# A change to a kernel

A Trainium2 kernel in raw Bass. Each change is traced through the code before it is run; then its result is given, and at the end why.

## The inputs

From the reference program:

~~~python
D_MODEL = 1024
BATCH = 1
SEQ = 256
DEPTH = 2
CHUNK = 64
Q_BLOCK = 128
HEAD_DIM = 64
N_HEADS_FOX = 6
N_HEADS_SB = 5
N_HEADS_DSA = 5
W_FOX = N_HEADS_FOX * HEAD_DIM
W_SB = N_HEADS_SB * HEAD_DIM
W_DSA = N_HEADS_DSA * HEAD_DIM
KV_LATENT = 128
N_IDX_HEADS = 4
IDX_DIM = 64
TOPK_MAX = 256
ROPE_THETA = 500000.0
ROPE_DIM = HEAD_DIM // 4
D_FF = 2816
N_BRANCH = 3
EPS = 1e-6
D_IN = 3 * W_FOX + N_HEADS_FOX + 3 * W_SB + W_DSA + KV_LATENT + N_IDX_HEADS * IDX_DIM + IDX_DIM + N_IDX_HEADS + N_BRANCH * D_MODEL
GRID_W = 64
CTX_LEN = 256
N_MOD = 9
NA_HEADS = 8
NA_HEAD_DIM = 64
NA_WIDTH = NA_HEADS * NA_HEAD_DIM
NA_KH = 8
NA_KW = 16
POOL_WINDOWS = (2, 4, 8, 16)
POOL_GROUPS = len(POOL_WINDOWS)
POOL_WIDTH = D_MODEL - NA_WIDTH
POOL_GROUP_DIM = POOL_WIDTH // POOL_GROUPS
EVEN_IN_WIDTH = 3 * NA_WIDTH + POOL_WIDTH
EVEN_MIX_WIDTH = NA_WIDTH + POOL_WIDTH
CONV_WIDTH = D_MODEL
CONV_K = 3
N_EVEN = (DEPTH + 1) // 2
N_ODD = DEPTH // 2
RMS_EPS = 1e-6
NEG_INF = -1e30
def setup_inputs(seed=0):
    out = dict(first_inputs(seed))
    for name, value in second_inputs(seed + 1).items():
        if name != "x":
            out[name + "_2"] = value
    return out
def setup_inputs(seed=0):
    import zlib
    import numpy as np
    out = dict(_drawn_inputs(seed))
    spreads = {}
    factors = {'g_kv_latent': 6.521,
     'g_idx_k': 2.759,
     'g_ffn2': 3.691,
     'mod_b_2': 3.161,
     'norm_g_2': 3.961,
     'na_rpb_2': 8.0,
     'final_g_2': 2.828}
    for name, (base, spread) in spreads.items():
        noise = np.random.default_rng([zlib.crc32(name.encode()), seed]).standard_normal(out[name].shape)
        drawn = base * np.exp(spread * noise) if base else spread * noise
        out[name] = jnp.asarray(drawn.astype(out[name].dtype))
    for name, factor in factors.items():
        out[name] = (out[name] * factor).astype(out[name].dtype)
    return out
~~~

## The kernel

This version passes the check below. Parts that the changes do not touch are left out, as marked.

~~~python
import itertools
from contextlib import ExitStack
import concourse.bass as bass
import numpy as np
from concourse import mybir
ALU = mybir.AluOpType
ACT = mybir.ActivationFunctionType
F32 = mybir.dt.float32
F32R = mybir.dt.float32r
AX_X = mybir.AxisListType.X
P = 128
SEQ = 256
NB = SEQ // P
D = 1024
DC = D // P
# ... lines 16 to 25 left out
NEG = -1e30
LOWEST = -3e38
UNIT = 2048
RING = 3
# ... lines 30 to 32 left out
NPJ = GATES
# ... lines 34 to 39 left out
MOD = 256
SCALE = HD ** -0.5
CONSTS = {}
def constants():
    i = np.arange(P)
    parts = []
    def add(name, a):
# ... lines 47 to 49 left out
        at = sum(p.shape[1] for p in parts)
# ... lines 51 to 66 left out
    add("window", np.tile(np.where(ok, 0.0, NEG)[::-1], (2, 1)))
# ... lines 68 to 85 left out
def program(nc, t, out):
    with ExitStack() as ctx:
        made = {}
        def sem(name):
            if name not in made:
                made[name] = ctx.enter_context(nc.semaphore(name))
            return made[name]
        def sb(name, shape, dt=F32):
            return ctx.enter_context(nc.sbuf_tensor(name, shape, dt))
        ps = ctx.enter_context(nc.psum_tensor("ps", [P, 8, 512], F32))
        raw = sb("raw", [P, RING, UNIT])
        whi = sb("whi", [P, RING, UNIT], F32R)
        wlo = sb("wlo", [P, RING, UNIT], F32R)
        X = sb("X", [P, NB, D])
        C = sb("C", [P, NB, D])
        HThi = sb("HThi", [P, DC + 1, SEQ], F32R)
        HTlo = sb("HTlo", [P, DC + 1, SEQ], F32R)
# ... lines 103 to 110 left out
        work = sb("work", [P, 4096])
# ... lines 112 to 117 left out
        ident, ones = cc("ident"), cc("ones").broadcast_to([P, P])
# ... lines 119 to 122 left out
        PJ = arena[:, W0:W0 + 2 * NPJ].rearrange("p (b n) -> p b n", b=NB)
        GT = arena[:, W0 + 2 * NPJ:].rearrange("p (b n) -> p b n", b=NB)
# ... lines 125 to 130 left out
        def add_unit(*parts):
            units.append(parts)
            return len(units) - 1
        def kn1(w, row0, rows, n0, n):
            return w[row0:row0 + rows, n0:n0 + n]
        def kn(w, k0, nk, n0, n):
            return w[k0 * P:(k0 + nk) * P, n0:n0 + n].rearrange("(c p) n -> p c n", p=P)
        phases = []
        def phase(kind, **kw):
            phases.append(dict(kind=kind, **kw))
        x_writes = [0, 0]
        def ffn(w_gu, w_down, x, rstd=None, gate=None):
# ... lines 143 to 152 left out
        def wide_group(w, n0, n, evac):
            us = []
            for k0 in (0, 4):
                u = add_unit((kn(w, k0, 4, n0, n), 0, 4, n, P))
                us.append((u, [(k0 + c, P, c * n) for c in range(4)]))
            return us, n, evac
# ... lines 159 to 187 left out
        shares = {f: (made_by[f], [x for g in fs for x in mods[g]])
# ... lines 189 to 198 left out
        for l in range(DEPTH):
# ... lines 200 to 228 left out
            phase("dense", groups=[wide_group(t["w_out"][l], n0, 512, ("add", n0)) for n0 in (0, 512)])
            x_writes[0] += NB
            rstd = norm(X, vcols("g_ffn2", l * DC))
            ffn(t["w_ffn2_gu"][l], t["w_ffn2_down"][l], X, rstd)
        phase("final", second=False, x=X, writes=x_writes[0], sums=shares[3])
        x_writes[0] += NB
        def mcols(l, j, s):
            return modc[:, l, j * DC:(j + 1) * DC, s]
        for l in range(DEPTH):
            norm(X, mcols(l, 1, 0), mcols(l, 0, 0))
            ffn(t["ffn_w13_2"][l, 0], t["ffn_w2_2"][l, 0], X, gate=(2, l, 0))
            if l == 0:
                norm(C, mcols(l, 1, 1), mcols(l, 0, 1))
                ffn(t["ffn_w13_2"][l, 0], t["ffn_w2_2"][l, 0], C, gate=(2, l, 1))
            norm(X, mcols(l, 4, 0), mcols(l, 3, 0))
            if l == 0:
                w = t["even_w_in_2"][0]
                phase("dense", after_norm=True,
                      groups=[wide_group(w, n0, 512, ("copy", [PJ[:, b, n0:n0 + 512] for b in range(NB)]))
                              for n0 in range(0, 2048, 512)])
                norm(C, mcols(l, 4, 1), mcols(l, 3, 1))
                phase("dense", after_norm=True, later=True,
                      groups=[wide_group(w, n0, 512, ("copy", [GT[:, b, n0 - 512:n0] for b in range(NB)]))
                              for n0 in (512, 1024)])
                phase("near_turn")
                phase("near")
                phase("turn", flipped=4, src=[[work[:, 2048 + b * 512 + k * P:2048 + b * 512 + (k + 1) * P] for b in range(NB)]
                                              for k in range(4)])
                wo = t["even_w_out_2"][0]
            else:
                w = t["conv_w_in_2"][0]
# ... lines 260 to 268 stand in the diff
        phase("final", second=True, x=X, writes=x_writes[0])
        NU = len(units)
        s_raw = [sem(f"raw_landed{r}") for r in range(RING)]
        s_hi, s_used = sem("unit_hi"), sem("unit_used")
        s_lo, s_lo_pool = sem("unit_lo"), sem("unit_lo_by_pool")
        s_mod = [sem(f"mod_landed{h}") for h in range(2)]
        s_made = sem("mods_made")
        first_unit, u = [], 0
        for n, ph in enumerate(phases):
            first_unit.append(u)
# ... lines 279 to 284 left out
            if ph["kind"] == "ffn":
                u = ph["u0"] + 3 * GROUPS
            elif "groups" in ph:
                u = ph["groups"][-1][0][-1][0] + 1
        def close_phase(e, eng):
            eng.drain().then_inc(sem(f"phases_{e}"), 1)
        def open_phase(e, eng, n):
            if n and not phases[n]["kind"] in ("norm", "ffn", "final", "near_turn", "near") and not phases[n].get("after_norm"):
# ... lines 293 to 299 left out
            def take(name, n=1):
                seen[name] = seen.get(name, 0) + n
                eng.wait_ge(sem(name), seen[name])
            return take
        def turned_copier(eng, take, copy, read, turned="heads_turned"):
# ... lines 305 to 319 left out
        def linker(eng, name):
            n = [0]
            def link(i):
                n[0] += 1
                i.then_inc(sem(name), 1)
                eng.wait_ge(sem(name), n[0])
# ... lines 326 to 333 left out
        def split_hi(act, u, lead=0):
            r = u % RING
            act.wait_ge(s_raw[r], lead * 32 + 16 * raw_count(u))
            if u >= RING:
                act.wait_ge(s_used, lead * RING + (u - RING + 1))
# ... lines 339 to 341 left out
        def wait_lo(eng, u, lead=0):
            eng.wait_ge(s_lo, lead * RING + (u + 1))
            if u in pool_units:
                eng.wait_ge(s_lo_pool, pool_units.index(u) + 1)
        def split_lo(dve, u, lead=0):
            r = u % RING
            dve.wait_ge(s_hi, lead * RING + (u + 1))
            for rows, a, b in [(P, 0, UNIT - POOL_WORDS)] if u in pool_units else regions(u):
                i = nc.vector.tensor_tensor(wlo[0:rows, r, a:b], raw[0:rows, r, a:b],
                                            whi[0:rows, r, a:b].bitcast(F32), ALU.subtract)
            i.then_inc(s_lo, 1)
        class Splitter:
            def __init__(self, eng, fn):
                self.eng, self.fn, self.at = eng, fn, 0
            def upto(self, n):
                while self.at < min(n, NU):
                    self.fn(self.eng, self.at)
                    self.at += 1
# ... lines 360 to 371 left out
        def written(eng, ph, b):
            if ph["writes"]:
                eng.wait_ge(sem("c_written" if ph["x"] is C else "x_written"), ph["writes"] - NB + b + 1)
            elif ph["x"] is C:
                eng.wait_ge(sem("g_in"), 32)
            else:
                eng.wait_ge(sem("x_in"), 16)
        def follows(n):
            nx = phases[n + 1] if n + 1 < len(phases) else dict(kind=None)
# ... lines 381 to 387 stand in the diff
        rinv = small[:, 352:384]
        ssq, ssq2 = small[:, 384:392], small[:, 392:400]
        fl = small[:, 400:412].rearrange("p (b h) -> p b h", b=NB)
        fl2 = small[:, 412:424].rearrange("p (b h) -> p b h", b=NB)
        bfr = small[:, 424:430]
        g_latent, g_index, w_kv = work[:, 2304:2304 + P], work[:, 2432:2432 + HD], work[:, 2560:2560 + P]
        csum = small[:, 436:448].rearrange("p (b h) -> p b h", b=NB)
        score_add = work[:, 3584:4096].rearrange("p (b k) -> p b k", b=NB)
        csT = work[0:HF, 3328:3584]
        prob = [work[:, 0:512], work[:, 512:1024]]
        probT = [work[:, 1024:1536], work[:, 1536:2048]]
# ... lines 399 to 401 left out
        poolW = work[:, 3072:3584].rearrange("p (g f) -> p g f", g=4)
        def rows_of(h):
            return slice(64 * (h % 2), 64 * (h % 2) + 64)
        def softmax_items():
            items = []
            for h in range(HF):
                for b in range(NB):
                    n = (b + 1) * P
                    adds = [(ident[0:HF, h:h + 1].broadcast_to([HF, P]), csT[:, 0:n], 0, n)]
# ... lines 411 to 457 left out
        conv_in = [work[:, j * 512:j * 512 + SEQ + 2] for j in range(2)]
        conv_y = [work[:, 1024 + j * SEQ:1024 + (j + 1) * SEQ] for j in range(2)]
        conv_out = [work[:, 1536 + j * SEQ:1536 + (j + 1) * SEQ] for j in range(2)]
        gateB = GT.rearrange("p b n -> p (b n)")[:, 5120:6144]
# ... lines 462 to 465 left out
        def _(sp):
            sp.dma_start(cst[:], t["consts"]).then_inc(sem("consts_in"), 16)
            sp.dma_start(X[:], t["x"][0].rearrange("(b p) d -> p b d", p=P)).then_inc(sem("x_in"), 16)
            for src, chunk, row in t["vectors"]:
                sp.dma_start(work[row:row + src.shape[0], chunk * P:(chunk + 1) * P], src).then_inc(sem("vectors_in"), 16)
            def free(u, lead=0):
                if u >= RING or not isinstance(lead, int):
                    wait_lo(sp, u - RING, lead)
            def load(u):
                free(u)
                for src, at, c, n, rows in units[u]:
# ... lines 477 to 479 left out
                    sp.dma_start(dst, src).then_inc(s_raw[u % RING], 16)
# ... lines 481 to 485 left out
            def load_gu(ph, u, h, g0, lead=0):
# ... lines 487 to 489 left out
                for s in range(2):
                    sp.dma_start(dst[:, :, s, :], src[:, 4 * h:4 * h + 4, s, bass.ds(g0, GW)]).then_inc(s_raw[u % RING], 16)
            def load_down(ph, u, r0, lead=0):
                free(u, lead)
                for c in range(2):
                    sp.dma_start(raw[:, u % RING, c * D:(c + 1) * D],
                                 ph["down"][bass.ds(r0 + c * P, P), :]).then_inc(s_raw[u % RING], 16)
# ... lines 497 to 521 left out
        def _(pool):
# ... lines 523 to 528 left out
            link = linker(pool, "mod_chain")
            def mod_load(part, i, at):
                l, m, _ = part[i // 2]
                dst = mod_raw[at][i % 2].rearrange("p (c n) -> p c n", c=4)
                pool.dma_start(dst, kn(t["mod_w_2"][l], 4 * (i % 2), 4, m * MOD, MOD)).then_inc(s_mod[i % 2], 16)
            def modulate(ph, at, beside):
# ... lines 535 to 537 left out
                for i, (_, m, accs) in enumerate(part):
                    beside(i)
                    units_before[0] += 1
                    for st, acc in enumerate(accs):
                        for half in range(2):
                            if st == 0:
                                pool.wait_ge(s_mod[half], 16 * units_before[0])
# ... lines 545 to 573 left out
            for n, ph in enumerate(phases):
                if ph["kind"] == "beside_end":
                    for u, j, c, *p in ph["pieces"]:
# ... lines 577 to 580 left out
                        nc.gpsimd.tensor_tensor(wlo[at], raw[at], whi[at].bitcast(F32), ALU.subtract).then_inc(s_lo_pool, 1)
# ... lines 582 to 611 left out
        def _(pe):
# ... lines 613 to 615 left out
            def three(o, lh, ll, wh, wl, first, last):
                mm(o, lh, wh, first, False)
                mm(o, ll, wh, False, False)
                return mm(o, lh, wl, False, last)
            def turn(chunks, done, freed, at_4=lambda: None, behind=lambda: None, flipped=0):
                for m, blocks in enumerate(chunks):
                    bank = (m // 2) % 4
# ... lines 623 to 636 left out
            taken, summed = [], []
            def settle(owed, name):
                while owed:
                    owed.pop()
                    take(name)
            columns = []
            def sums_of(share, bank):
                settle(summed, "mods_added")
                made, parts = share
                pe.wait_ge(s_made, made)
                accs = [[acc[:, at:at + P] for at in range(k * P, acc.shape[-1], MOD)]
                        for _, m, accs in parts for k in range(MOD // P) for acc in accs]
                columns.extend((ps[:, bank, at:at + 1], acc) for at, acc in enumerate(accs))
            def sum_columns(n=None):
                for o, acc in columns[:n]:
                    for j, a in enumerate(acc):
                        i = mm(o, a, cc("ones"), j == 0, j == len(acc) - 1)
                if columns and (n is None or n >= len(columns)):
                    i.then_inc(sem("mods_summed"), 1)
                    summed.append(1)
                del columns[:n]
            def part(u, j, c, n, ev):
# ... lines 659 to 667 left out
                if c == 3:
                    i.then_inc(s_used, 1)
# ... lines 670 to 701 left out
            def gate_rows(ph, half, bank):
                j, l, st = ph["gate"]
                for k in range(4):
                    i = mm(ps[:, bank, k * P:(k + 1) * P],
                           modc[:, l, j * DC + half * 4 + k, st:st + 1].broadcast_to([P, P]), ident)
                i.then_inc(sem("gate_turned"), 1)
            def dense(ph, nx, nb):
                gs = ph["groups"]
                waits = gs[0][2][0] not in ("add", "addgate")
# ... lines 711 to 713 left out
                for g, (us, w, ev) in enumerate(gs):
                    if g >= 2 and waits:
                        take("group_read")
                    bank = 2 * (g % 2)
                    if g == 1:
                        settle(summed, "mods_added")
                    def part(u, ks, blocks):
                        wait_lo(pe, u)
                        r = u % RING
                        for kc, rows, at in ks:
                            first = u == us[0][0] and kc == ks[0][0]
                            last = u == us[-1][0] and kc == ks[-1][0]
                            for b in blocks:
                                i = three(ps[:, bank + b, 0:w], HThi[0:rows, kc, b * P:(b + 1) * P],
                                          HTlo[0:rows, kc, b * P:(b + 1) * P],
                                          whi[0:rows, r, at:at + w], wlo[0:rows, r, at:at + w], first, last)
                        return i
                    if g == 0 and ph.get("after_norm"):
                        for b in range(NB):
                            for u, ks in us:
                                take("h_ready")
                                i = part(u, ks, [b])
                                if b == NB - 1:
                                    i.then_inc(s_used, 1)
                                elif nb and u == us[0][0]:
                                    norm_turn(nb, 1)
                    elif nx and g == len(gs) - 1:
                        for u, ks in us:
                            i = part(u, ks, [0])
                        i.then_inc(sem("block_out"), 1)
                        (u, ks), (u2, ks2) = us
                        part(u, ks, [1]).then_inc(s_used, 1)
                        if nx["shift"] is None:
                            norm_turn(nx, 0)
                        part(u2, ks2, [1]).then_inc(s_used, 1)
                    else:
                        for u, ks in us:
                            part(u, ks, range(NB)).then_inc(s_used, 1)
# ... lines 752 to 757 stand in the diff
                    written(pe, ph, b)
                else:
                    take("rms_ready")
                for half in range(2):
                    for k in range(4):
                        o = ps[:, 4 + 2 * b + half, k * P:(k + 1) * P]
                        src = ph["x"][:, b, (4 * half + k) * P:(4 * half + k + 1) * P]
                        i = nc.tensor.transpose(o, src, ident) if plain else mm(o, src, unit_rms[b])
                    i.then_inc(sem("h_turned" if plain or half else "h_scaled"), 1)
            def ffn(ph, nx, nb):
                u0, f = ph["u0"], ph["f"]
                n0 = f * GROUPS
                def gu(u, k0, lead, blocks=range(NB)):
                    wait_lo(pe, u, lead)
                    for c in range(4):
                        for b in blocks:
                            i = three(ps[:, b, :], HThi[:, k0 + c, b * P:(b + 1) * P], HTlo[:, k0 + c, b * P:(b + 1) * P],
                                      whi[:, u % RING, c * 512:(c + 1) * 512], wlo[:, u % RING, c * 512:(c + 1) * 512],
                                      k0 + c == 0, k0 + c == DC - 1)
                    if NB - 1 in blocks:
                        i.then_inc(s_used, 1)
# ... lines 779 to 798 left out
                def step(lead, first):
# ... lines 800 to 806 left out
                    i.then_inc(s_used, 1)
# ... lines 808 to 837 left out
                down(d9, 1, 1, 0).then_inc(s_used, 1)
# ... lines 839 to 841 left out
                down(d10, 1, 1, 1, last=True).then_inc(s_used, 1)
# ... lines 843 to 854 left out
            for n, ph in enumerate(phases):
# ... lines 856 to 892 left out
                elif kind == "index":
                    for b in range(NB):
                        n_k = (b + 1) * P
# ... lines 896 to 910 left out
                    mm(ps[:, 4, 8:8 + HF], cc("upto"), fl2[:, 1, :], False, True).then_inc(sem("forget_summed"), 1)
# ... lines 912 to 939 left out
                elif kind == "stick":
# ... lines 941 to 945 left out
                    def acc(h):
                        take("stick_l1")
                        A, l1 = sb_z[h], sb_L[h]
                        mm(A[:, 0:P], cc("after"), l1[:, 0:P])
                        mm(A[:, P:SEQ], cc("after"), l1[:, P:SEQ], True, False)
                        mm(A[:, P:SEQ], ones, l1[:, SEQ:SBW], False, True)
                        mm(A[:, SEQ:SBW], cc("after"), l1[:, SEQ:SBW]).then_inc(sem("stick_acc"), 1)
# ... lines 953 to 962 left out
                    beside.go(next(quota))
                    for h in range(HS + 2):
                        if h < HS:
                            acc(h)
                        if h >= 2:
                            pv(h - 2)
                        beside.go(next(quota))
                elif kind == "final":
                    if ph.get("sums"):
# ... lines 972 to 991 stand in the diff
            take = taker(act)
            link = linker(act, "act_chain")
            split = Splitter(act, split_hi)
            A = nc.scalar.activation
            copy_turned = turned_copier(act, take, lambda o, x, by: A(o, x, ACT.Copy, scale=by), "heads_read_act")
            copy_rest = turned_copier(act, take, lambda o, x, by: A(o, x, ACT.Copy, scale=by), "rest_read", "rest_turned")
            def hi_of_turned(dst, done, wait):
                for m in range(0, len(dst), 2):
                    bank = (m // 2) % 4
                    take(wait)
                    for j, (rows, o) in enumerate(dst[m:m + 2]):
                        i = A(o, ps[0:rows, bank, j * SEQ:(j + 1) * SEQ], ACT.Copy)
                    i.then_inc(sem(done), 1)
            def turn_dst(src, tile):
                return [(blocks[0].shape[-1], tile[0:blocks[0].shape[-1], m, :]) for m, blocks in enumerate(src)]
            def exps(items, between=lambda n: beside.item(n), scale=SCALE):
                for n, it in enumerate(items):
# ... lines 1009 to 1011 left out
                    A(prob[n % 2][:, 0:it["n"]], ps[:, n % 2, 0:it["n"]], ACT.Exp, bias=nmx[:, n:n + 1], scale=scale,
# ... lines 1013 to 1017 left out
            def part(u, j, c, n, ev):
                if c == 1:
                    split.upto(u + RING)
                if (j, c) == (1, 3):
                    act.wait_ge(s_used, u + 1)
# ... lines 1023 to 1033 left out
            def root(b):
                A(ssq2[:, b:b + 1], ssq[:, b:b + 1], ACT.Sqrt, scale=1.0 / D, bias=eps).then_inc(sem("root"), 1)
            def norm_block(ph, b):
                if ph["shift"] is not None:
                    square(ph, b)
                    root(b)
                for half in range(2):
                    if ph["shift"] is not None and half == 0:
                        take("h_scaled")
                        for k in range(4 * half, 4 * half + 4):
                            i = A(hf[:, k, b * P:(b + 1) * P], ps[:, 4 + 2 * b + half, (k % 4) * P:(k % 4 + 1) * P],
                                  ACT.Identity, scale=ph["gain"][:, k:k + 1], bias=ph["shift"][:, k:k + 1])
                        link(i)
                    else:
                        take("h_gained")
                    A(HThi[:, 4 * half:4 * half + 4, b * P:(b + 1) * P],
                      hf[:, 4 * half:4 * half + 4, b * P:(b + 1) * P], ACT.Copy).then_inc(sem("h_hi"), 1)
            def gate_copy(ph, half, bank, coef):
                take("gate_turned")
                A(gateB[:, half * 512:(half + 1) * 512], ps[:, bank, :], ACT.Copy, scale=coef).then_inc(sem("gate_read"), 1)
            for n, ph in enumerate(phases):
# ... lines 1055 to 1080 left out
                elif kind == "ffn":
                    split.upto(first_unit[n] + RING)
                    u0, n0 = ph["u0"], ph["f"] * GROUPS
                    def silu(lead):
                        act.wait_ge(s_used, lead * RING + (u0 + 2) if isinstance(lead, int) and lead == 0
                                    else lead * RING + (u0 + 1))
                        for b in range(NB):
                            scale = 1.0 if ph["rstd"] is None else ph["rstd"][:, b:b + 1]
                            A(sg[:, b, :], ps[:, b, 0:GW], ACT.Silu, scale=scale).then_inc(sem("ffn_silu"), 1)
                    def act_hi(lead, own=0):
                        act.wait_ge(sem("ffn_turned"), lead + (n0 + 1))
                        A(AT[own][0][:], ps[:, 2, :].rearrange("p (c t) -> p c t", c=2), ACT.Copy).then_inc(sem("ffn_act_hi"), 1)
# ... lines 1093 to 1100 left out
                    if n == 1:
                        for st, name in enumerate(("c", "c_ctx")):
                            r = VEC_ROWS[name]
                            A(cond[:, :, st], vec[:, r:r + DC], ACT.Silu).then_inc(sem("conditions"), 1)
# ... lines 1105 to 1120 left out
                elif kind == "dense":
# ... lines 1122 to 1127 left out
                    for g, (us, w, ev) in enumerate(ph["groups"]):
                        last = us[-1][0]
                        split.upto(last + (RING - 1 if follows(n) and g == len(ph["groups"]) - 1 else RING))
                        if ev[0] == "copy":
                            act.wait_ge(s_used, last + 1)
# ... lines 1133 to 1146 left out
                elif kind == "prepare":
# ... lines 1148 to 1152 left out
                    for at, size in ((0, P), (2, HD)):
                        A(ssq2[:, at:at + 2], ssq[:, at:at + 2], ACT.Sqrt, scale=1.0 / size, bias=eps).then_inc(sem("root"), 1)
# ... lines 1155 to 1157 left out
                elif kind == "near":
                    def pool_step(n):
                        if n % 2 and 3 <= n <= 9:
                            take("pool_scaled")
                            A(HThi[:, 4 + (n - 3) // 2, :], pool_out[(n - 3) // 2 % 2], ACT.Copy).then_inc(sem("pool_hi"), 1)
# ... lines 1163 to 1165 left out
                elif kind == "index":
                    for b in range(NB):
                        take("index_dots")
                        for h2 in range(2):
                            w = (b + 1) * P
                            o = work[:, 1024 + (2 * b + h2) * 512:1024 + (2 * b + h2 + 1) * 512].rearrange("p (h k) -> p h k", h=2)
                            i = A(o[:, :, 0:w], ps[:, 2 * b + h2, :].rearrange("p (h k) -> p h k", h=2)[:, :, 0:w], ACT.Relu)
                        i.then_inc(sem("index_relu"), 1)
                    take("forget_sum")
                    link(A(fl2[:], fl[:], ACT.Abs))
                    link(A(fl2[:], fl2[:], ACT.Exp, scale=-1.0))
                    A(fl2[:], fl2[:], ACT.Ln, bias=1.0).then_inc(sem("forget_ln"), 1)
                    beside.go(sum(PACE["index"]))
                    copy_rest(rest_chunks(), None)
                elif kind == "stick":
                    for h in range(HS):
                        take("stick_z")
                        link(A(sb_L[h], sb_z[h][:, 0:SBW], ACT.Abs, scale=SCALE))
                        i = A(sb_L[h], sb_L[h], ACT.Exp, scale=-1.0)
                    link(i)
                    for h in range(HS):
                        A(sb_L[h], sb_L[h], ACT.Ln, bias=1.0).then_inc(sem("stick_L"), 1)
                    quota = iter(PACE["stick"])
                    beside.go(next(quota))
                    for h in range(HS):
                        beside.go(next(quota))
                        take("stick_arg")
                        A(sb_a[h], sb_a[h], ACT.Exp).then_inc(sem("stick_exp"), 1)
# ... lines 1194 to 1207 stand in the diff
            take = taker(dve)
            link = linker(dve, "dve_chain")
            split = Splitter(dve, split_lo)
            V = nc.vector
            def lo_of_turned(src):
                for m in range(0, len(src), 2):
                    bank = (m // 2) % 4
                    take("turned_hi")
                    for j, blocks in enumerate(src[m:m + 2]):
                        rows = blocks[0].shape[-1]
                        i = V.tensor_tensor(HTlo[0:rows, m + j, :], ps[0:rows, bank, j * SEQ:(j + 1) * SEQ],
                                            HThi[0:rows, m + j, :].bitcast(F32), ALU.subtract)
                    i.then_inc(sem("turned_read"), 1)
            def copy(o, x, by):
                return V.tensor_copy(o, x) if by == 1.0 else V.tensor_scalar(o, x, by, None, ALU.mult)
            copy_turned = turned_copier(dve, take, copy, "heads_read_dve")
            pv_seen = [0]
            def run_items(items, ys, between=lambda n: beside.item(n), scale=SCALE):
# ... lines 1226 to 1228 left out
                def sums(first, last, bank, outs):
                    dve.wait_ge(sem("item_pv"), base + last)
                    link(V.reciprocal(rinv[:, first:last], rsum[:, first:last]))
                    at = first
                    for o in outs:
                        n = 2 * o.shape[1]
                        r = rinv[:, at:at + n].rearrange("p (h b) -> p h b", b=NB).unsqueeze(3).broadcast_to([P, n // 2, NB, HD])
                        y = ps[:, bank, (at - first) * HD:(at - first + n) * HD].rearrange("p (h b d) -> p h b d", b=NB, d=HD)
                        i = V.tensor_tensor(o, y, r, ALU.mult)
# ... lines 1238 to 1240 left out
                for n in range(N + 2):
                    if n < N:
# ... lines 1243 to 1250 left out
                        V.tensor_scalar(nmx[:, n:n + 1], mx[:, n:n + 1], -scale, None, ALU.mult).then_inc(sem("item_max"), 1)
# ... lines 1252 to 1287 left out
            def mod_add(share, bank):
                take("mods_summed")
                at, owed = 0, []
                for (l, n_s), parts in itertools.groupby(share[1], lambda x: (x[0], len(x[2]))):
                    parts = list(parts)
                    nk, k0 = len(parts) * (MOD // P), parts[0][1] * (MOD // P)
                    assert [m for _, m, _ in parts] == list(range(parts[0][1], parts[0][1] + len(parts)))
                    r = VEC_ROWS["mod_b"] + l * NMOD * DC + k0
                    i = V.tensor_tensor(modc[:, l, k0:k0 + nk, 0:n_s], ps[:, bank, at:at + nk * n_s].rearrange("p (k s) -> p k s", s=n_s),
                                        vec[:, r:r + nk].unsqueeze(2).broadcast_to([P, nk, n_s]), ALU.add)
                    at += nk * n_s
                    for s3 in range(3):
                        j0, j1 = max(k0, (3 * s3 + 1) * DC), min(k0 + nk, (3 * s3 + 2) * DC)
                        if j0 < j1:
                            owed.append((l, s3, j0, j1, n_s))
                if owed:
                    link(i)
                for l, s3, j0, j1, n_s in owed:
                    r = VEC_ROWS["norm_g"] + (l * 3 + s3) * DC + j0 - (3 * s3 + 1) * DC
                    for st in range(n_s):
                        m = modc[:, l, j0:j1, st]
                        i = V.scalar_tensor_tensor(out=m, in0=m, scalar=1.0, in1=vec[:, r:r + j1 - j0], op0=ALU.add, op1=ALU.mult)
                i.then_inc(sem("mods_added"), 1)
# ... lines 1311 to 1313 left out
            def norm_scale(ph, b):
                if ph["shift"] is not None:
                    rstd = rst[:, 2 * ph["k"]:2 * ph["k"] + 2]
                    link(inverse_root(rstd, b))
                    V.tensor_scalar(unit_rms[b], ident, rstd[:, b:b + 1], None, ALU.mult).then_inc(sem("rms_ready"), 1)
            def norm_parts(ph, b):
                if ph["shift"] is None:
                    for half in range(2):
                        take("h_turned")
                        V.tensor_tensor(hf[:, 4 * half:4 * half + 4, b * P:(b + 1) * P],
                                        ps[:, 4 + 2 * b + half, :].rearrange("p (k t) -> p k t", k=4),
                                        ph["gain"][:, 4 * half:4 * half + 4].unsqueeze(2).broadcast_to([P, 4, P]),
                                        ALU.mult).then_inc(sem("h_gained"), 1)
                else:
                    take("h_turned")
                    for k in range(4, 8):
                        i = V.tensor_scalar(hf[:, k, b * P:(b + 1) * P], ps[:, 5 + 2 * b, (k - 4) * P:(k - 3) * P],
                                            ph["gain"][:, k:k + 1], ph["shift"][:, k:k + 1], ALU.mult, ALU.add)
                    i.then_inc(sem("h_gained"), 1)
                for half in range(2):
                    take("h_hi")
                    at = (slice(None), slice(4 * half, 4 * half + 4), slice(b * P, (b + 1) * P))
                    V.tensor_tensor(HTlo[at], hf[at], HThi[at].bitcast(F32), ALU.subtract).then_inc(sem("h_ready"), 1)
            def norm_first(ph, b):
                if b == 0:
                    norm_scale(ph, 0)
                if b == (0 if ph["shift"] is None else 1):
                    norm_parts(ph, 0)
            for n, ph in enumerate(phases):
                kind = ph["kind"]
                split.upto(first_unit[n] + RING - 1 if n else 0)
                if kind in ("latent", "turn_index", "softmax"):
                    beside.go(ahead(kind))
                open_phase("dve", dve, n)
                if kind == "norm":
                    for b in range(1 if follows(n - 1) else 0, NB):
                        norm_scale(ph, b)
                        norm_parts(ph, b)
                        split.upto(first_unit[n] + b + 1)
                    if ph["shift"] is None:
                        rstd = rst[:, 2 * ph["k"]:2 * ph["k"] + 2]
                        for b in range(NB):
                            i = inverse_root(rstd, b)
                        link(i)
                        V.tensor_scalar(half_rstd, rstd, 0.5, None, ALU.mult).then_inc(sem("rstd_ready"), 1)
                    elif phases[n - 1].get("sums"):
                        mod_add(phases[n - 1]["sums"], 3)
                    split.upto(first_unit[n] + RING)
                elif kind == "final":
                    take("g_in", 16 if ph["second"] else 32)
                    for b in range(NB):
                        take("root")
                        link(V.reciprocal(ssq2[:, b:b + 1], ssq2[:, b:b + 1]))
                        V.scalar_tensor_tensor(out=(xn if ph["second"] else X)[:, b, :], in0=X[:, b, :], scalar=ssq2[:, b:b + 1],
                                               in1=gB, op0=ALU.mult, op1=ALU.mult
                                               ).then_inc(sem("final_done" if ph["second"] else "x_written"), 1)
                elif kind == "turn":
                    lo_of_turned(ph["src"])
                elif kind == "ffn":
                    split.upto(first_unit[n] + RING)
                    u0, n0 = ph["u0"], ph["f"] * GROUPS
                    def times_up(lead):
                        for b in range(NB):
                            dve.wait_ge(sem("ffn_silu"), lead * 2 + (2 * n0 + b + 1))
                            if ph["rstd"] is None:
                                i = V.tensor_tensor(av[:, b, :], sg[:, b, :], ps[:, b, GW:2 * GW], ALU.mult)
                            else:
                                i = V.scalar_tensor_tensor(out=av[:, b, :], in0=ps[:, b, GW:2 * GW], scalar=ph["rstd"][:, b:b + 1],
                                                           in1=sg[:, b, :], op0=ALU.mult, op1=ALU.mult)
                        i.then_inc(sem("ffn_act"), 1)
                    def act_lo(lead, own=0):
                        dve.wait_ge(sem("ffn_act_hi"), lead + (n0 + 1))
                        V.tensor_tensor(AT[own][1][:], ps[:, 2, :].rearrange("p (c t) -> p c t", c=2), AT[own][0][:].bitcast(F32),
# ... lines 1387 to 1402 left out
                    for b in range(NB):
                        if b == 0:
                            take("ffn_out")
                        else:
                            dve.wait_ge(s_used, u0 + 3 * GROUPS)
                        y = ps[:, 4 + 2 * b:6 + 2 * b, :].rearrange("p a n -> p (a n)")
                        if ph["gate"]:
                            link(V.tensor_tensor(xn[:, b, :], y, gateB, ALU.mult))
                            V.tensor_tensor(x[:, b, :], x[:, b, :], xn[:, b, :], ALU.add).then_inc(sem(name), 1)
                        else:
                            V.scalar_tensor_tensor(out=x[:, b, :], in0=y, scalar=0.5, in1=x[:, b, :],
                                                   op0=ALU.mult, op1=ALU.add).then_inc(sem(name), 1)
# ... lines 1415 to 1420 left out
                elif kind == "dense":
# ... lines 1422 to 1424 left out
                    for g, (us, w, ev) in enumerate(ph["groups"]):
# ... lines 1426 to 1431 left out
                        if ev[0] == "merge":
                            _, r, n0 = ev
                            dve.wait_ge(s_used, last + 1)
# ... lines 1435 to 1445 left out
                        elif ev[0] in ("add", "addgate"):
                            n0 = ev[1]
                            final = g == len(ph["groups"]) - 1
                            for b in range(NB):
                                if final and b == 0 and follows(n):
                                    take("block_out")
                                else:
                                    dve.wait_ge(s_used, last + 1)
# ... lines 1454 to 1456 left out
                                else:
                                    gated = work[:, (P2 + b) * 512:(P2 + b + 1) * 512]
                                    link(V.tensor_tensor(gated, p, gateB[:, n0:n0 + 512], ALU.mult))
                                    i = V.tensor_tensor(o, o, gated, ALU.add)
                                if final:
                                    i.then_inc(sem("x_written"), 1)
# ... lines 1463 to 1476 left out
                elif kind == "latent":
                    take("latent_turned")
                    V.tensor_copy(work[:, 512:512 + SEQ], ps[:, 0, 0:SEQ]).then_inc(sem("latent_copied"), 1)
# ... lines 1480 to 1489 left out
                elif kind == "index":
# ... lines 1491 to 1500 left out
                    dve.wait_ge(sem("group_taken"), (len(PJ_LATER) + 3 * D // 512) * ph["l"] + 1)
                    V.tensor_tensor(fl[:], PJ[:, :, FA:FA + HF], bfr.unsqueeze(1).broadcast_to([P, NB, HF]),
                                    ALU.add).then_inc(sem("forget_sum"), 1)
# ... lines 1504 to 1543 left out
                elif kind == "near":
                    dve.wait_ge(sem("near_ready"), 16)
                    out4 = work[:, 2048:3072].rearrange("p (b h d) -> p h b d", b=NB, d=HD)
                    def pool_step(n):
# ... lines 1548 to 1551 left out
                        if n % 2 and n <= 7:
                            g = n // 2
                            take("pool_mapped")
                            V.tensor_scalar(pool_out[g % 2], ps[:, 7, 0:SEQ], vcol("pool_scale", g), None,
                                            ALU.mult).then_inc(sem("pool_scaled"), 1)
# ... lines 1557 to 1562 left out
                elif kind == "stick":
                    before = cc("before")
                    def logs(h):
                        z, l1, ls = sb_z[h][:, 0:SBW], sb_L[h], sb_a[h]
                        take("stick_L")
                        link(V.tensor_scalar(ls, z, SCALE, 0.0, ALU.mult, ALU.min))
                        link(V.tensor_tensor(ls, ls, l1, ALU.subtract))
                        link(V.scalar_tensor_tensor(out=l1, in0=z, scalar=-SCALE, in1=ls, op0=ALU.mult, op1=ALU.add))
                        V.tensor_tensor(l1[:, 0:P], l1[:, 0:P], before, ALU.mult)
                        V.tensor_tensor(l1[:, SEQ:SBW], l1[:, SEQ:SBW], before, ALU.mult).then_inc(sem("stick_l1"), 1)
                    def argument(h):
                        take("stick_acc")
                        V.tensor_tensor(sb_a[h], sb_z[h][:, 0:SBW], sb_a[h], ALU.add).then_inc(sem("stick_arg"), 1)
                    def weight(h):
                        take("stick_exp")
                        a = sb_a[h]
                        V.tensor_tensor(a[:, 0:P], a[:, 0:P], before, ALU.mult)
                        V.tensor_tensor(a[:, SEQ:SBW], a[:, SEQ:SBW], before, ALU.mult).then_inc(sem("stick_a"), 1)
# ... lines 1581 to 1586 left out
                            argument(h - 1)
                        if h >= 2:
                            weight(h - 2)
                        beside.go(next(quota))
                    def done(h0, h1, bank):
                        V_ = PJ[:, :, QB + HD * h0:QB + HD * h1].rearrange("p b (h d) -> p h b d", d=HD)
                        return V.tensor_copy(V_, ps[:, bank, 0:2 * HD * (h1 - h0)].rearrange("p (h b d) -> p h b d", b=NB, d=HD))
                    take("stick_pv", HS - 1)
                    done(0, 4, 4)
# ... lines 1596 to 1601 stand in the diff
                    for h in range(2):
# ... lines 1603 to 1608 stand in the diff
                            take("conv_tap")
# ... lines 1610 to 1621 stand in the diff
    "w_up_fox", "w_up_sb", "w_up_dsa", "w_out", "w_ffn2_gu", "w_ffn2_down", "g_final", "ctx_2",
    "mod_w_2", "ffn_w13_2", "ffn_w2_2", "even_w_in_2", "even_w_out_2",
    "na_rpb_2", "pool_w_2", "conv_w_in_2", "conv_w_out_2", "final_g_2",
    "g_ffn1", "g_mix", "g_ffn2", "c_2", "c_ctx_2", "mod_b_2", "norm_g_2", "pool_scale_2", "conv_w_2",
]
_VECTORS = [("g_ffn1", "g_ffn1"), ("g_mix", "g_mix"), ("g_ffn2", "g_ffn2"), ("c", "c_2"), ("c_ctx", "c_ctx_2"),
            ("norm_g", "norm_g_2"), ("pool_scale", "pool_scale_2"), ("conv_w", "conv_w_2"), ("mod_b", "mod_b_2")]
def place_vectors(t):
    t["vectors"], t["vector_chunks"] = [], []
# ... lines 1631 to 1637 left out
        at, n = 0, ap.shape[0]
# ... lines 1639 to 1663 left out
~~~

## The check

Each version is built for the chip and then run in the instruction-level simulator with its race detector on. The run must end, and the outputs must be finite and agree with the reference within bounds. A version can fail by a data race, a semaphore race, a deadlock, NaN or inf, wrong values, a read of memory that it has not written, or a refusal by the build. The simulator fills memory that was never written with NaN and refuses most reads of bytes that still belong to an earlier tile.

## Change 1, to the kernel above

~~~diff
--- before.py
+++ after.py
@@ -260,9 +260,12 @@
                 phase("dense", after_norm=True,
                       groups=[wide_group(w, n0, 512, ("copy", [GT[:, b, n0:n0 + 512] for b in range(NB)]))
                               for n0 in range(0, 3072, 512)])
-                phase("conv", sums=shares[7])
                 wo = t["conv_w_out_2"][0]
-            phase("dense", gate=(5, l, 0), groups=[wide_group(wo, n0, 512, ("addgate", n0)) for n0 in (0, 512)])
+                us = [(add_unit((kn(wo, k0, 4, n0, 512), 0, 4, 512, P)), n0) for k0 in (0, 4) for n0 in (0, 512)]
+                phase("conv", sums=shares[7], gate=(5, l, 0),
+                      groups=[([(u, []) for u, at in us if at == n0], 512, ("addgate", n0)) for n0 in (0, 512)])
+            if l == 0:
+                phase("dense", gate=(5, l, 0), groups=[wide_group(wo, n0, 512, ("addgate", n0)) for n0 in (0, 512)])
             x_writes[0] += NB
             norm(X, mcols(l, 7, 0), mcols(l, 6, 0))
             ffn(t["ffn_w13_2"][l, 1], t["ffn_w2_2"][l, 1], X, gate=(8, l, 0))
@@ -381,7 +384,7 @@
             if n < 0:
                 return None
             ph = phases[n]
-            own = ph["x"] if ph["kind"] == "ffn" else X if ph["kind"] == "dense" and ph["groups"][0][2][0] in ("add", "addgate") else None
+            own = ph["x"] if ph["kind"] == "ffn" else X if ph["kind"] in ("dense", "conv") and ph["groups"][0][2][0] in ("add", "addgate") else None
             return nx if nx["kind"] == "norm" and nx["x"] is own else None
         KV = small[:, 0:256].rearrange("p (b n) -> p b n", b=NB)
         mx, nmx, rsum = maxima[:], small[:, 288:320], small[:, 320:352]
@@ -752,6 +755,8 @@
                 if waits and not ph.get("later"):
                     for _ in range(min(2, len(gs))):
                         take("group_read")
+                if ph.get("gate"):
+                    take("gate_read", 2)
             def norm_turn(ph, b):
                 plain = ph["shift"] is None
                 if plain:
@@ -972,20 +977,50 @@
                         sums_of(ph["sums"], 3)
                         sum_columns(16)
                 elif kind == "conv":
-                    sums_of(ph["sums"], 4)
-                    for k in range(DC):
-                        bank = k % 4
-                        if k % 4 == 0:
-                            take("conv_z")
-                        if k >= 4:
-                            take("conv_split")
-                        for b in range(NB):
-                            nc.tensor.transpose(ps[:, bank, b * P:(b + 1) * P], GT[:, b, 1024 + k * P:1024 + (k + 1) * P], ident)
-                            i = nc.tensor.transpose(ps[:, bank, SEQ + b * P:SEQ + (b + 1) * P], GT[:, b, k * P:(k + 1) * P], ident)
-                        i.then_inc(sem("conv_turned"), 1)
-                        sum_columns(4)
-                    for _ in range(4):
-                        take("conv_split")
+                    sums_of(ph["sums"], 3)
+                    sum_columns(16)
+                    units_of = [us for us, _, _ in ph["groups"]]
+                    def product(k, b):
+                        for g, us in enumerate(units_of):
+                            u, at = us[k // 4][0], k % 4 * 512
+                            i = three(ps[:, 4 + 2 * g + b, :], HThi[:, k, b * P:(b + 1) * P], HTlo[:, k, b * P:(b + 1) * P],
+                                      whi[:, u % RING, at:at + 512], wlo[:, u % RING, at:at + 512], k == 0, k == DC - 1)
+                            if k % 4 == 3 and b == NB - 1:
+                                i.then_inc(s_used, 1)
+                        return i
+                    for n_k in range(DC + 3):
+                        if n_k < DC:
+                            k, bank = n_k, n_k % 3
+                            if k % 4 == 0:
+                                take("conv_z")
+                            if k >= 3:
+                                pe.wait_ge(sem("conv_split"), k - 2)
+                            for b in range(NB):
+                                nc.tensor.transpose(ps[:, bank, b * P:(b + 1) * P], GT[:, b, 1024 + k * P:1024 + (k + 1) * P], ident)
+                                i = nc.tensor.transpose(ps[:, bank, SEQ + b * P:SEQ + (b + 1) * P], GT[:, b, k * P:(k + 1) * P], ident)
+                            i.then_inc(sem("conv_turned"), 1)
+                            if k < 4:
+                                sum_columns(4)
+                            elif k == 6:
+                                settle(summed, "mods_added")
+                                gate_rows(ph, 0, 3)
+                        if n_k >= 3:
+                            k = n_k - 3
+                            pe.wait_ge(sem("conv_split"), k + 1)
+                            if k % 4 == 0:
+                                for us in units_of:
+                                    wait_lo(pe, us[k // 4][0])
+                            i = product(k, 0)
+                            if k == DC - 1:
+                                i.then_inc(sem("block_out"), 1)
+                            if k < 4:
+                                product(k, 1)
+                            elif k == 6:
+                                take("gate_read")
+                                gate_rows(ph, 1, 3)
+                    for k in range(4, DC):
+                        product(k, 1)
+                    take("gate_read")
                 close_phase("pe", pe)
         @block.scalar
         def _(act):
@@ -1194,14 +1229,20 @@
                     for n_d in quota:
                         beside.go(n_d)
                 elif kind == "conv":
+                    split.upto(first_unit[n] + RING)
                     for k in range(DC + 1):
                         if k < DC:
                             take("conv_turned")
-                            link(A(conv_in[k % 2][:, 1:1 + SEQ], ps[:, k % 4, 0:SEQ], ACT.Copy))
+                            link(A(conv_in[k % 2][:, 1:1 + SEQ], ps[:, k % 3, 0:SEQ], ACT.Copy))
                             A(conv_y[k % 2], conv_in[k % 2][:, 0:SEQ], ACT.Copy, scale=vcol("conv_w", k)).then_inc(sem("conv_tap"), 1)
                         if k:
                             take("conv_value")
                             A(HThi[:, k - 1, :], conv_out[(k - 1) % 2], ACT.Copy).then_inc(sem("conv_hi"), 1)
+                        if k == 6:
+                            split.upto(first_unit[n] + 4)
+                    for half in range(2):
+                        gate_copy(ph, half, 3, 1.0)
+                    norm_block(follows(n), 0)
                 close_phase("act", act)
         @block.vector
         def _(dve):
@@ -1596,6 +1637,7 @@
                     take("stick_pv")
                     done(4, HS, 0)
                 elif kind == "conv":
+                    split.upto(first_unit[n] + RING - 1)
                     for z in conv_in:
                         V.memset(z[:, 0:1], 0.0)
                         V.memset(z[:, 1 + SEQ:2 + SEQ], 0.0)
@@ -1603,6 +1645,7 @@
                         c = 1024 + h * 512
                         V.tensor_tensor(GT[:, :, c:c + 512], GT[:, :, c:c + 512], GT[:, :, c + 1024:c + 1536],
                                         ALU.mult).then_inc(sem("conv_z"), 1)
+                    split.upto(first_unit[n] + RING)
                     for k in range(DC + 1):
                         if k < DC:
                             z, y = conv_in[k % 2], conv_y[k % 2]
@@ -1610,12 +1653,27 @@
                             for j in (1, 2):
                                 link(V.scalar_tensor_tensor(out=y, in0=z[:, j:j + SEQ], scalar=vcol("conv_w", j * DC + k), in1=y,
                                                             op0=ALU.mult, op1=ALU.add))
-                            V.tensor_tensor(conv_out[k % 2], ps[:, k % 4, SEQ:2 * SEQ], y, ALU.mult).then_inc(sem("conv_value"), 1)
+                            V.tensor_tensor(conv_out[k % 2], ps[:, k % 3, SEQ:2 * SEQ], y, ALU.mult).then_inc(sem("conv_value"), 1)
                         if k:
                             take("conv_hi")
                             V.tensor_tensor(HTlo[:, k - 1, :], conv_out[(k - 1) % 2], HThi[:, k - 1, :].bitcast(F32),
                                             ALU.subtract).then_inc(sem("conv_split"), 1)
-                    mod_add(ph["sums"], 4)
+                        if k == 5:
+                            mod_add(ph["sums"], 3)
+                        if k == 6:
+                            split.upto(first_unit[n] + 4)
+                    take("gate_read", 2)
+                    for b in range(NB):
+                        if b == 0:
+                            take("block_out")
+                        else:
+                            dve.wait_ge(s_used, first_unit[n] + 4)
+                        x = X[:, b, :].rearrange("p (g n) -> p g n", g=2)
+                        gated = work[:, b * D:(b + 1) * D].rearrange("p (g n) -> p g n", g=2)
+                        y = ps[:, 4:8, :].rearrange("p (g b) n -> p b g n", g=2)[:, b]
+                        link(V.tensor_tensor(gated, y, gateB.rearrange("p (g n) -> p g n", g=2), ALU.mult))
+                        V.tensor_tensor(x, x, gated, ALU.add).then_inc(sem("x_written"), 1)
+                        norm_first(follows(n), b)
                 close_phase("dve", dve)
 _ORDER = [
     "x", "w_ffn1_gu", "w_ffn1_down", "w_in", "b_forget", "g_kv_latent", "w_kv_up", "g_idx_k",
~~~

### Trace

1. The diff, hunk by hunk.
 - Hunk 260: for `l == 1` the `conv` phase takes over the output product. It adds four units of `conv_w_out_2`, with `groups`, `gate=(5, l, 0)` and the existing `sums=shares[7]`. The gated `dense` phase stays for `l == 0` only.
 - Hunk 384: `follows` accepts `conv` as an owner of X.
 - Hunk 752: PE `dense` takes two `gate_read` if gated.
 - Hunk 972: PE `conv` now has transposes in banks 0 to 2, column sums and gate rows in bank 3, and products in banks 4 to 7. It uses `conv_split`, `s_used`, `block_out` and `gate_read`.
 - Hunk 1194: ACT `conv` gets splits, bank `k % 3`, two `gate_copy` calls and `norm_block(follows(n), 0)`.
 - Hunks 1596 to 1610: DVE gets splits, `mod_add(ph["sums"], 3)` at `k == 5`, the gated residual through `work`, and `norm_first`.

2. Units. `us` holds u0 (k0 0, n0 0), u1 (0, 512), u2 (4, 0) and u3 (4, 512). The groups hold [u0, u2] and [u1, u3]. `u = ph["groups"][-1][0][-1][0] + 1` gives u3 + 1, so `first_unit` advances by 4. In `product`, `us[k // 4][0]` picks u0/u1 for k 0 to 3 and u2/u3 for k 4 to 7, with `at = k % 4 * 512` inside UNIT 2048. The indices agree.

3. Can the ring of 3 stall? u3 reuses u0's slot, so `split_hi` needs one `s_used` increment from this phase. PE posts it in `product(3, 1)`, at n_k = 6, for u0 and then u1. ACT calls `split.upto(first_unit[n] + 4)` at its k = 6, after `conv_turned` 7, which PE posts earlier in that same n_k = 6. PE first waits for u3 at n_k = 7, `product(4, 0)`. DVE splits u3 at its k = 6. No cycle forms there.

4. Transpose banks. At k = 3 PE reuses bank 0 after `pe.wait_ge(sem("conv_split"), k - 2)`, that is 1. The first `conv_split` follows `conv_value` 1, so ACT's copy of bank 0 and DVE's multiply out of it are done. At k = 7, bank 1, the wait is for 5, which covers k = 4, the last user. Products run only after `conv_split >= k + 1`, hence after both HThi and HTlo of that k.

5. Bank 3. Are the sums and gate rows kept apart? The sums take 16 columns at the start and 4 at each of k = 0 to 3, at most 32, as the eight calls of four did before. DVE reads them at k = 5 and increments `mods_added`; PE runs `settle(summed, "mods_added")` at k = 6 before `gate_rows(ph, 0, 3)`. The second half waits `take("gate_read")`. Here the question closes, given that earlier `gate_read` counts in the left-out lines of `ffn` and `dense` agree with hunk 752; those lines are not printed.

6. The accumulators. `product(k, 1)` for k 4 to 7 is deferred to the tail, and each of banks 4 to 7 has its own accumulation with `first` at k = 0 and `last` at k = 7. The Trainium skill's PSUM page says `first_mm` clears only the bank that holds the output, so four open groups in four banks do not disturb each other. DVE reads banks 4 and 6 after `block_out`, and 5 and 7 after `s_used` reaches u3's increment.

7. `gated` in `work[:, 0:1024]` and `1024:2048` covers conv_in, conv_y and conv_out. DVE reaches it after `block_out`, posted after PE saw `conv_split` 8, hence after every `conv_hi`. `gateB` is flat 5120:6144 of GT, block 1's columns 2048:3072, read by the `conv_z` multiplies. ACT writes it only after `gate_turned`, which PE posts after both `conv_z` takes.

8. What followed the removed adjacency? Before, the order was conv, dense, norm, ffn. Now norm comes directly after conv: `follows(n)` reads `phases[n + 1]`, and `norm_block(follows(n), 0)` needs it to be that norm. So for the norm, `phases[n - 1]` is the conv, which carries `sums=shares[7]`.

9. The DVE branch for `norm` reads: `if ph["shift"] is None: ... elif phases[n - 1].get("sums"): mod_add(phases[n - 1]["sums"], 3)`. This norm has `shift` = `mcols(l, 6, 0)`, which is not None. The `elif` was meant for a norm after a phase with `sums` whose own DVE branch has no `mod_add`, such as the first `final`. Here it fires as well, so shares[7] is added twice: once in conv at `k == 5`, once in norm.

10. Does the second call get its semaphore? `mod_add` starts with `take("mods_summed")`, which raises DVE's `seen` by one and waits for that total. Let the count before conv be m. Conv's PE increments once, when `sum_columns(4)` uses up the last columns, to m + 1; DVE's k = 5 take waits for m + 1. The norm's take waits for m + 2.

11. Could PE supply m + 2? The increment is guarded by `if columns and (...)`, and `del columns[:n]` has emptied the list; it must be empty, or DVE's k = 5 take would itself never pass. A further `sum_columns()` in PE's left-out norm lines would therefore post nothing. A new `sums_of` would need a later phase: after this norm come only the last gated ffn and `final` with `second=True`, which has no sums.

12. Even an increment in that ffn could not come in time. DVE stands in norm before `split.upto(first_unit[n] + RING)`, and PE's `gu` needs `wait_lo` on the ffn's units, at least the later ones in the ring, from DVE. Block 0 and block 1 of the norm finish first, then DVE stays in `mod_add`, PE and ACT stall behind the missing splits and activations, and the last output never starts.

13. Weighing: the conv traffic itself closes in the printed lines. The extra `take("mods_summed")` is met on every schedule, before any wrong doubled modulation could be written. The forecast is a hang in DVE's norm after conv; the unseen `gate_read` counts are a smaller doubt.

Verdict before the run: it deadlocks (chance of passing: 4 in 100).

### Result

The version failed with a data race.

~~~text
PsumBankConflict: PSUM bank conflict (core 0): DVE READ(ps) and the earlier PE WRITE(ps) both use PSUM bank 5, partitions 0-31, and nothing orders them: the earlier instruction is PE instruction #10196 and engine DVE is only synchronized with PE instructions through #10191.
Prior Instruction I-9244 :  PE Matmult out=[dt.float32@ps_set+2560:[[4096, 128], [1, 128]]] in=[dt.float32@work_set+3584:[[4096, 128], [1, 128]], dt.float32@X_set+512:[[2048, 128], [1, 128]]] start_tensor_calc=True stop_tensor_calc=True tile_size=(128, 128) tile_position=(0, 0) 
Current Instruction I-13903 : DVE TensorTensor wait:S[unit_used]>=364 out=[dt.float32@work_set+1024:[[4096, 128], [1, 1024]]] in=[dt.float32@ps_set+2560:[[4096, 128], [1024, 2], [1, 512]], dt.float32@arena_set+16020:[[17044, 128], [1, 1024]]] op=AluOpType.mult  update:S[dve_chain]++1
~~~

## Trying a fix

The message's DVE read of `ps_set+2560`, two banks 1024 apart, is the `b == 1` gated multiply on banks 5 and 7, released by `unit_used` 364. The PE write is `norm_turn`, block 0, half 1, from `X_set+512`, into bank 4 + 2 * 0 + 1 = 5. DVE's `norm_first` posts `rms_ready` before its block 1 multiply, so PE may overwrite bank 5 unread. The change's `4 + 2 * g + b` is the slip: block 0 must own banks 4 and 5, as in the norm and ffn. Relaying the banks closes it; another wait would delay the norm. Step 9's second `mod_add` is also real, since `conv` now precedes a norm with `sums` set; its branch must exclude `conv`.

~~~diff
--- before.py
+++ after.py
@@ -984,5 +984,5 @@
                         for g, us in enumerate(units_of):
                             u, at = us[k // 4][0], k % 4 * 512
-                            i = three(ps[:, 4 + 2 * g + b, :], HThi[:, k, b * P:(b + 1) * P], HTlo[:, k, b * P:(b + 1) * P],
+                            i = three(ps[:, 4 + 2 * b + g, :], HThi[:, k, b * P:(b + 1) * P], HTlo[:, k, b * P:(b + 1) * P],
                                       whi[:, u % RING, at:at + 512], wlo[:, u % RING, at:at + 512], k == 0, k == DC - 1)
                             if k % 4 == 3 and b == NB - 1:
@@ -1398,5 +1398,5 @@
                         link(i)
                         V.tensor_scalar(half_rstd, rstd, 0.5, None, ALU.mult).then_inc(sem("rstd_ready"), 1)
-                    elif phases[n - 1].get("sums"):
+                    elif phases[n - 1].get("sums") and phases[n - 1]["kind"] != "conv":
                         mod_add(phases[n - 1]["sums"], 3)
                     split.upto(first_unit[n] + RING)
@@ -1671,5 +1671,5 @@
                         x = X[:, b, :].rearrange("p (g n) -> p g n", g=2)
                         gated = work[:, b * D:(b + 1) * D].rearrange("p (g n) -> p g n", g=2)
-                        y = ps[:, 4:8, :].rearrange("p (g b) n -> p b g n", g=2)[:, b]
+                        y = ps[:, 4 + 2 * b:6 + 2 * b, :]
                         link(V.tensor_tensor(gated, y, gateB.rearrange("p (g n) -> p g n", g=2), ALU.mult))
                         V.tensor_tensor(x, x, gated, ALU.add).then_inc(sem("x_written"), 1)
~~~

Block 0's products now sit in banks 4 and 5, which DVE has read before it posts `rms_ready` for block 0; banks 6 and 7 are read before block 1's. The four accumulations still have one bank each. Excluding `conv` removes the wait for a `mods_summed` increment that nothing posts. The remaining risk lies in left-out lines: where `square` writes its scratch beside `gated` in `work`, and what PE's norm does with `sums`. A pass is likelier than not. Chance of passing: 80 in 100.

The patched version passed the check.

The pass confirms that the race is gone and that nothing else fails in the check; the patched version was not run on a chip. The patch cures the fault by layout: it adds no wait and keeps the overlap of block 0's norm with block 1's residual. The condition on `mod_add` was not tested alone. The forecast's "that nothing posts" rests partly on PE's left-out norm lines, and so is likely, not proven.

## Why change 1 failed

Work that starts early on block 0 may reuse only banks whose reads come before a signal that it waits for. Here the only such signal in the printed lines, `rms_ready`, stands after DVE's block 0 read and before its block 1 read. Before the change the gated `dense` accumulated in banks 0 to 3 and the norm turned in 4 to 7, so the two did not meet.

The second fault has its own rule: a branch that finds its work by a key of the preceding phase must be checked when the order of phases changes. `conv` used to be followed by `dense`, never by a norm.

A chip could be harmed by the bank fault (not run): the Trainium skill's PSUM page says that a TensorE write and a VectorE read in one bank and quadrant at once raise an error, and block 1's product could be overwritten before it is read.

The trace in hindsight. Step 6 is true in its words but stopped short. "DVE reads banks 4 and 6 after `block_out`, and 5 and 7 after `s_used`" checked that the products were complete, not that the banks stay untouched until the reads end. Step 8 named the norm now following conv but did not look at its bank line, `o = ps[:, 4 + 2 * b + half, k * P:(k + 1) * P]`, or at `norm_first(follows(n), b)` releasing PE between the two reads. Both were printed. Step 13's "the conv traffic itself closes in the printed lines" therefore does not hold.

The double `mod_add` of steps 9 to 12 is a second fault, likely a hang (not run alone), met only after this read. The patched version removes it with `phases[n - 1]["kind"] != "conv"`. The verdict foresaw a failure, but not the one that came first.

To carry over. When a phase is put directly before another that starts early on finished blocks, compare the PSUM banks the early work writes with those still to be read for the later block, and, where they share a bank, find the wait that puts the read before the write.
